# A change to a kernel

A Trainium2 kernel in raw Bass. Each change is traced through the code before it is run; then its result is given, and at the end why.

## The inputs

From the reference program:

~~~python
D_MODEL = 2048
BATCH = 1
SEQ = 256
DEPTH = 1
HEAD_DIM = 128
N_HEADS_FOX = 8
N_HEADS_DIL = 8
DIL_PATTERNS = ((128, 1), (512, 4), (2048, 16))
Q_BLOCK = 128
D_FF = 5632
CONV_WIDTH = 3
EPS = 1e-6
NEG_INF = -1e30
W_FOX = N_HEADS_FOX * HEAD_DIM
W_DIL = N_HEADS_DIL * HEAD_DIM
IN_SPLITS = (W_FOX, W_FOX, W_FOX, N_HEADS_FOX, W_DIL, W_DIL, W_DIL, D_MODEL, D_MODEL)
IN_COLS = sum(IN_SPLITS)
kernel_name = "hybrid_fox_dilated_convffn"
_drawn_inputs = setup_inputs
def setup_inputs(seed: int = 0) -> dict:
    key = jax.random.key(seed)
    ks = jax.random.split(key, 20)
    f32 = jnp.float32
    def nrm(k, shape, scale):
        return jax.random.normal(k, shape, f32) * scale
    return {
        "x": jax.random.normal(ks[0], (BATCH, SEQ, D_MODEL), f32),
        "g_attn": 1.0 + nrm(ks[1], (DEPTH, D_MODEL), 0.02),
        "w_in": nrm(ks[2], (DEPTH, D_MODEL, IN_COLS), D_MODEL ** -0.5),
        "b_forget": 3.0 + nrm(ks[3], (DEPTH, N_HEADS_FOX), 0.5),
        "g_q_fox": 1.0 + nrm(ks[4], (DEPTH, N_HEADS_FOX, HEAD_DIM), 0.02),
        "g_k_fox": 1.0 + nrm(ks[5], (DEPTH, N_HEADS_FOX, HEAD_DIM), 0.02),
        "g_q_dil": 1.0 + nrm(ks[6], (DEPTH, N_HEADS_DIL, HEAD_DIM), 0.02),
        "g_k_dil": 1.0 + nrm(ks[7], (DEPTH, N_HEADS_DIL, HEAD_DIM), 0.02),
        "w_br_fox": nrm(ks[8], (DEPTH, W_FOX, D_MODEL), W_FOX ** -0.5),
        "w_br_dil": nrm(ks[9], (DEPTH, W_DIL, D_MODEL), W_DIL ** -0.5),
        "w_out": nrm(ks[10], (DEPTH, D_MODEL, D_MODEL), D_MODEL ** -0.5),
        "g_ffn": 1.0 + nrm(ks[11], (DEPTH, D_MODEL), 0.02),
        "w_up": nrm(ks[12], (DEPTH, D_MODEL, 2 * D_FF), D_MODEL ** -0.5),
        "w_conv": nrm(ks[13], (DEPTH, CONV_WIDTH, 2 * D_FF), CONV_WIDTH ** -0.5),
        "b_conv": nrm(ks[14], (DEPTH, 2 * D_FF), 0.02),
        "w_down": nrm(ks[15], (DEPTH, D_FF, D_MODEL), D_FF ** -0.5),
    }
def setup_inputs(seed=0):
    import zlib
    import numpy as np
    out = dict(_drawn_inputs(seed))
    spreads = {}
    factors = {'g_attn': 6.108,
     'g_q_fox': 8.0,
     'g_k_fox': 8.0,
     'g_q_dil': 8.0,
     'g_k_dil': 8.0,
     'g_ffn': 3.962,
     'b_conv': 3.969}
    for name, (base, spread) in spreads.items():
        noise = np.random.default_rng([zlib.crc32(name.encode()), seed]).standard_normal(out[name].shape)
        drawn = base * np.exp(spread * noise) if base else spread * noise
        out[name] = __import__('jax').numpy.asarray(drawn.astype(out[name].dtype))
    for name, factor in factors.items():
        out[name] = (out[name] * factor).astype(out[name].dtype)
    return out
~~~

## The kernel

This version passes the check below. Parts that the changes do not touch are left out, as marked.

~~~python
import numpy as np
from contextlib import ExitStack
import concourse.bass as bass
from concourse import mybir
P = 128
SEQ = 256
RT = SEQ // P
DM = 2048
HD = 128
NHEADS = 16
D_FF = 5632
NB = 512
KU = 2
UNIT = KU * NB
UPR = 8
KT = DM // P
RAW_SLOTS = 4
# ... lines 18 to 22 left out
BLOCKS = D_FF // NB
CT = NB // P
RING = 6
QU = 2
HK = KU * QU
# ... lines 28 to 45 left out
    before = 2 * PAIRS if q < QU else 0
# ... lines 47 to 77 left out
GATE_PARTS = ("P3", "P5", "P6")
# ... lines 79 to 104 left out
ROUND_BANKS = ((2, 3), (0, 1), (2, 3))
OUT_BANKS = ((6, 7), (1, 3), (0, 2))
def ffn_units():
# ... lines 108 to 143 left out
    units += [("D", BLOCKS - 2, u) for u in range(LATE - 1, UPR)]
    units += [("D", BLOCKS - 1, u) for u in range(UPR)]
# ... lines 146 to 152 left out
SLOTS = 10
SHIFTED = (14, 15)
def seeded(i):
# ... lines 156 to 161 stand in the diff
    return next((m for m in range(k + 1, len(LOADS)) if slot_of(m) == slot_of(k)), len(LOADS))
def load_count(k):
    before = raw_use(FF_UNIT - 1)[1] if slot_of(k) < RAW_SLOTS else 0
    return before + sum(slot_of(m) == slot_of(k) for m in range(k + 1))
LAST_OWN = ("P5", "P6", "P3", "P1")
# ... lines 167 to 190 left out
def decoder_layer(nc, x, x_t, smalls, consts, w_in, w_fox, w_dil, w_out, w_up, w_down, decay_dram, out):
# ... lines 192 to 200 left out
    w_in_v, w_fox_v, w_dil_v = rows_of(w_in), rows_of(w_fox), rows_of(w_dil)
    w_out_v = rows_of(w_out)
    ctx = ExitStack()
    with ctx:
        def sb(name, shape, dt=f32):
            return ctx.enter_context(nc.sbuf_tensor(name, shape, dt))
        def sem(name):
            return ctx.enter_context(nc.semaphore(name))
        raw = sb("raw", [P, RAW_SLOTS, UNIT])
        raw_x = sb("raw_x", [P, QU, UNIT])
        raw_y = sb("raw_y", [P, QU, UNIT])
        w_hi = sb("w_hi", [P, RING, KU, NB], f32r)
        w_lo = sb("w_lo", [P, RING, KU, NB], f32r)
        act_a = sb("actA", [P, KT * 2 * SEQ], f32r)
        act_b = sb("actB", [P, KT * 2 * SEQ], f32r)
        actA = act_a[:, :].rearrange("p (k s) -> p k s", s=2 * SEQ)
# ... lines 217 to 229 left out
        acc = ctx.enter_context(nc.psum_tensor("acc", [P, 8, 512], f32))
        bank = [acc[:, i, :] for i in range(8)]
# ... lines 232 to 238 left out
        xr = work[:, 4096:8192].rearrange("p (r n) -> p r n", r=RT)
        xt = work[:, 0:4096].rearrange("p (k s) -> p k s", k=KT)
# ... lines 241 to 261 left out
        def gate_part(name, kt):
            if name in GATE_PARTS:
                part = parts_g[:, GATE_PARTS.index(name), kt, :]
                return part[:, 0:P], part[:, P:2 * P]
            if name in ("P1", "P7"):
                part = own[:, ("P1", "P7").index(name), kt, :]
# ... lines 268 to 286 left out
        def last_of(name, k):
            if name in LAST_OWN:
                part = own_more[:, LAST_OWN.index(name), k, :]
# ... lines 290 to 296 left out
        def hidden_of(i):
            return actA[:, 2 * CT:3 * CT, :] if i % 2 else actA[:, 3 * CT:4 * CT, :]
# ... lines 299 to 329 left out
        raw_at = [raw[:, s, :] for s in range(RAW_SLOTS)] + [
# ... lines 331 to 344 left out
        slope = st[:, 64:65]
        lf_keep = st[:, 48:64]
        x_in = [sem(f"x_in{r}") for r in range(RT)]
        xt_in = [sem(f"xt_in{u}") for u in range(UPR)]
        smalls_in, consts_in, wf_in, x_again, out_done = (
            sem("smalls_in"), sem("consts_in"), sem("wf_in"), sem("x_again"), sem("out_done"))
        second_tile = sem("second_tile")
        first_tile, gains_in, tile_high, tile_split, warm_data = (
            sem("first_tile"), sem("gains_in"), sem("tile_high"), sem("tile_split"), sem("warm_data"))
        w_loaded = {s: sem(f"w_loaded{s}") for s in range(SLOTS) if s < RAW_SLOTS or s in FIRST_SLOTS}
        x_loaded = [sem(f"x_loaded{q}") for q in range(QX)]
        y_loaded = [sem(f"y_loaded{q}") for q in range(QX)]
        x_summed = [sem(f"x_summed{q}") for q in range(QX)]
        y_summed = [sem(f"y_summed{q}") for q in range(QX)]
        hi_done, lo_done, used = sem("hi_done"), sem("lo_done"), sem("unit_used")
        sums_x, ms_x, rs_x, rs_x8 = sem("sums_x"), sem("ms_x"), sem("rs_x"), sem("rs_x8")
        h_hi, h_lo, ident_in, pad_done, rs_scaled = (
            sem("h_hi"), sem("h_lo"), sem("ident_in"), sem("pad_done"), sem("rs_scaled"))
# ... lines 363 to 381 left out
        gate_ready, val_ready, tap2, conv_done, silu_done = (
            sem("gate_ready"), sem("val_ready"), sem("tap2"), sem("conv_done"), sem("silu_done"))
# ... lines 384 to 389 left out
        a_ready, a_hi, a_lo, d_added = sem("a_ready"), sem("a_hi"), sem("a_lo"), sem("d_added")
        d_seeded = sem("d_seeded")
# ... lines 392 to 396 left out
        biased, slope_now, warm, row0_done = sem("biased"), sem("slope_now"), sem("warm"), sem("row0_done")
# ... lines 398 to 401 left out
        def _(sp):
            def load(R, u, col):
                n = HEAD_AT[R, u]
                if n == RAW_SLOTS:
                    sp.wait_ge(tile_split, KU)
                elif n > RAW_SLOTS:
                    sp.wait_ge(lo_done, n - RAW_SLOTS)
                s = n % RAW_SLOTS
                sp.dma_start(raw[:, s, :].rearrange("p (k n) -> p k n", k=KU),
                             w_in_v[:, KU * u:KU * u + KU, col:col + NB]).then_inc(w_loaded[s], 16)
# ... lines 412 to 450 left out
            def load_unit(unit):
# ... lines 452 to 455 left out
                elif unit[0] == "D":
# ... lines 457 to 461 left out
                sp.dma_start(to, src).then_inc(w_loaded[s], 16)
            for u in range(UPR):
                k = slice(KU * u, KU * u + KU)
                if u == 0:
                    sp.dma_start(raw[:, 0, 0:NB], w_in_v[:, 0, 0:NB]).then_inc(first_tile, 16)
                    sp.dma_start(xt[:, k, :], x_t[:, k, :]).then_inc(xt_in[0], 16)
# ... lines 468 to 478 stand in the diff
                if u == 3:
                    sp.dma_start(xr[:, 1, :], x_rows[:, 1, :]).then_inc(x_in[1], 16)
            sp.dma_start(smalls_sb[:, S_WC:S_N], smalls[:, S_WC:S_N]).then_inc(smalls_in, 16)
            for u in range(UPR):
                load(2, u, 2048)
# ... lines 484 to 487 left out
            for k in range(RAW_SLOTS):
                sp.wait_ge(lo_done, GATE_UNIT - RAW_SLOTS + k)
                load_gate(k)
            for n, unit in enumerate(GATES, GATE_UNIT):
                if unit[0] != "H":
                    k = GATE_LOAD_AT[unit] + RAW_SLOTS
                    sp.wait_ge(lo_done, n)
# ... lines 495 to 501 left out
                if name == "P5":
                    sp.wait_ge(lo_done, n)
# ... lines 504 to 527 left out
            for n, unit in enumerate(FFN, FF_UNIT):
# ... lines 529 to 535 left out
                if unit == ("S", 1, "P6", 0):
                    sp.wait_ge(lo_done, n)
                    for k in SHIFTED:
                        load_unit(LOADS[next_in_slot(k)])
                if name == "P5":
                    sp.wait_ge(lo_done, n)
                    load_b21(i, q)
                elif name == "P2" and i + 1 < BLOCKS:
                    if fourth_by_transfer(i, q):
                        sp.wait_ge(lo_done, n)
# ... lines 546 to 554 left out
                elif name == "P4" and i + 1 < BLOCKS:
                    sp.wait_ge(lo_done, n)
# ... lines 557 to 559 left out
                        load_b22(FULL, QU)
                    elif i == WHOLE - 1 and q == QX - 2:
                        sp.wait_ge(more_lo, LAST_AT["P5"])
                        load_b22(WHOLE, QX - 1)
# ... lines 564 to 569 stand in the diff
        @block.tensor
        def _(pe):
            def rows_unit(n, act, kts, banks, first, last, row0=None, onto_seed=False):
                pe.wait_ge(lo_done, n)
                s = n % RING
                for r in range(RT):
                    for k, kt in enumerate(kts):
                        a_h = act[:, kt, r * P:(r + 1) * P]
                        a_l = act[:, kt, SEQ + r * P:SEQ + (r + 1) * P]
                        o = banks[r][:, :]
                        nc.tensor.matmul(o, lhsT=a_h, rhs=w_hi[:, s, k, :], start=first and k == 0, stop=False,
                                         skip_group_check=onto_seed)
                        nc.tensor.matmul(o, lhsT=a_h, rhs=w_lo[:, s, k, :], start=False, stop=False,
                                         skip_group_check=onto_seed)
                        mm = nc.tensor.matmul(o, lhsT=a_l, rhs=w_hi[:, s, k, :], start=False,
                                              stop=last and k == KU - 1, skip_group_check=onto_seed)
                    if row0 is not None and r == 0:
                        mm.then_inc(row0, 1)
                mm.then_inc(used, 1)
            def plain_unit(n, act, kts, o0, o1, u0_wait, rows=(0, 1)):
                pe.wait_ge(lo_done, n)
                s = n % RING
                for r in rows:
# ... lines 593 to 595 left out
                    for k, kt in enumerate(kts):
                        a_h = act[:, kt, r * P:(r + 1) * P]
                        a_l = act[:, kt, SEQ + r * P:SEQ + (r + 1) * P]
# ... lines 599 to 602 left out
                        mm = nc.tensor.matmul(o, lhsT=a_l, rhs=w_hi[:, s, k, :], start=False,
# ... lines 604 to 606 left out
            def product_unit(n, name, q, o, first, last):
                pe.wait_ge(lo_done, n)
                s = n % RING
                for k in range(KU):
                    if q == QX - 1:
                        a_h, a_l = last_of(name, k)
                    else:
                        part = part_of(name)[:, KU * q + k, :] if q < QU else more_of(name)[:, k, :]
                        a_h, a_l = part[:, 0:P], part[:, P:2 * P]
# ... lines 616 to 619 left out
                    mm = nc.tensor.matmul(o, lhsT=a_l, rhs=w_hi[:, s, k, :], start=False, stop=last and k == KU - 1,
                                          skip_group_check=True)
                mm.then_inc(used, 1)
            def transpose_block(src, banks, ready):
                for b in range(2):
                    for j in range(2):
                        for r in range(RT):
                            t = nc.tensor.matmul(banks[b][:, j * SEQ + r * P:j * SEQ + (r + 1) * P],
                                                 lhsT=src(r, (2 * b + j) * P), rhs=ident, is_transpose=True,
                                                 start=j == 0 and r == 0, stop=j == 1 and r == RT - 1)
                    t.then_inc(ready, 1)
            def transpose_heads(nth, half):
# ... lines 632 to 634 left out
                for j in range(2):
                    for r in range(RT):
# ... lines 637 to 650 left out
            def attend_values(h, v0, v1):
                pe.wait_ge(pt_copied, h + 1)
                if not (isinstance(h, int) and h == 0):
                    pe.wait_ge(o_lo, h)
                nc.tensor.matmul(bank[6][:, 0:SEQ], lhsT=v0, rhs=prob_t[:, 0:2 * P], start=True, stop=False)
                nc.tensor.matmul(bank[6][:, P:SEQ], lhsT=v1, rhs=prob_t[:, 2 * P:3 * P],
# ... lines 657 to 683 stand in the diff
                    nc.tensor.matmul(bank[7][:, :], lhsT=actB[:, KT - 1, 0:P], rhs=actB[:, KT - 1, :], start=True,
                                     stop=True)
            pe.wait_ge(warm_data, 1)
            keep_warm(WARM_UP)
            turned = {14: (0, 0), 15: (0, 1), 20: (1, 0), 22: (1, 1)}
            for slot, (R, u) in enumerate(HEAD_UNITS):
                banks = [bank[b] for b in ROUND_BANKS[R]]
                if R == 2 and u == 0:
# ... lines 692 to 699 stand in the diff
                    rows_unit(slot, actA, (KU * u, KU * u + 1), banks, u == 0, u == UPR - 1)
                if slot in turned:
                    transpose_heads(turned[slot][0], turned[slot][1])
                if slot == 15:
                    pe.wait_ge(wf_split, 2)
                    pe.wait_ge(pad_done, 1)
                    for kt in range(KT):
                        mm = nc.tensor.matmul(bank[6][:, :], lhsT=wf[:, 16 * kt:16 * kt + P],
                                              rhs=actA[:, kt, :], start=kt == 0, stop=kt == KT - 1)
                    mm.then_inc(fa_ready, 1)
# ... lines 710 to 716 left out
                if slot == 17:
                    pe.wait_ge(fa_out, 1)
                    for r in range(RT):
                        for n in range(2):
                            col = SEQ * n + r * P
                            mm = nc.tensor.matmul(bank[5][:, 8 * r:8 * r + 8], lhsT=fa_t[:, col:col + P],
                                                  rhs=smalls_sb[0:16, S_SEL:S_SEL + 8],
                                                  start=n == 0, stop=n == 1)
                    mm.then_inc(fa_rows, 1)
            def gate_product(n, c, name, q):
# ... lines 727 to 747 left out
                for k in range(KU):
                    kt = KU * q + k
                    a_h, a_l = gate_part(name, kt)
# ... lines 751 to 755 left out
                    mm = nc.tensor.matmul(o, lhsT=a_l, rhs=w_hi[:, s, k, :], start=False, stop=kt == HK - 1,
                                          skip_group_check=True)
                mm.then_inc(used, 1)
            def gate_plain(n, c, side, j):
# ... lines 760 to 767 left out
                for r, o in enumerate((bank[second_bank], bank[0]) if side else (bank[first_bank], bank[3])):
                    if side and r and j == 0:
                        pe.wait_ge(g_u0, c + 1)
                    for k in range(KU):
                        kt = 2 * HK + KU * j + k
                        a_h = actA[:, kt, r * P:(r + 1) * P]
                        a_l = actA[:, kt, SEQ + r * P:SEQ + (r + 1) * P]
# ... lines 775 to 778 left out
                        mm = nc.tensor.matmul(o, lhsT=a_l, rhs=w_hi[:, s, k, :], start=False, stop=kt == KT - 1,
# ... lines 780 to 856 left out
            for c in range(3):
                banks = [bank[b] for b in OUT_BANKS[c]]
# ... lines 859 to 920 left out
            def plain_up(n, i, side, j, rows=(0, 1)):
                if i == 0 and side == 1 and j % 2 == 0:
                    pe.wait_ge(plain_lo, j // 2 + 1)
                kt = KU * (2 * quarters(i) + j)
                o0, o1 = (bank[1], bank[0]) if side else (bank[2], bank[3])
                act = actA if kt < 3 * CT else actB
# ... lines 927 to 933 stand in the diff
                if u == 0:
                    pe.wait_ge(a_lo, i + 1)
                if u % 2 == 0:
                    if i == BLOCKS - 2 and c == 2:
                        pe.wait_ge(c12_done, BLOCKS)
# ... lines 939 to 956 stand in the diff
                    if unit == ("D", BLOCKS - 2, LATE - 1):
                        turn_val(BLOCKS - 1)
                    elif unit[2] == LATE and unit[1] < BLOCKS - 2:
# ... lines 960 to 969 left out
                if unit[0] == "O":
                    u = unit[2]
                    rows_unit(n, actA, (KU * u, KU * u + 1), bank[6:8], u == 0, u == UPR - 1)
# ... lines 973 to 986 left out
        def _(act):
            def high(n):
# ... lines 989 to 1105 left out
            def last_high(name):
# ... lines 1107 to 1110 left out
                if name == "P7":
                    act.wait_ge(used, AT["U", FULL, 0, 0] + 1)
                nc.scalar.activation(last_half(name, 0), fp32_last[name], ACT.Copy,
# ... lines 1114 to 1117 left out
            def scaled_high(u):
                act.wait_ge(xt_in[u], 16)
                for kt in (KU * u, KU * u + 1):
                    nc.scalar.activation(actA[:, kt, 0:SEQ], xt[:, kt, :], ACT.Copy,
                                         scale=smalls_sb[:, S_GATT + kt:S_GATT + kt + 1]).then_inc(h_hi, 1)
            def first_high(kt):
                act.wait_ge((first_tile, w_loaded[0])[kt], 16)
                nc.scalar.activation(w_hi[:, 0, kt, :], raw[:, 0, kt * NB:(kt + 1) * NB], ACT.Copy)\
                    .then_inc(tile_high, 1)
# ... lines 1127 to 1130 left out
            act.wait_ge(second_tile, 16)
            nc.scalar.activation(w_hi[:, 1, 0, :], raw[:, 1, 0:NB], ACT.Copy).then_inc(tile_high, 1)
            act.wait_ge(w_loaded[1], 16)
            nc.scalar.activation(w_hi[:, 1, 1, :], raw[:, 1, NB:2 * NB], ACT.Copy).then_inc(hi_done, 1)
# ... lines 1135 to 1141 stand in the diff
                if u == 3:
                    act.dma_start(smalls_sb[:, 0:S_GATT], smalls[:, 0:S_GATT]).then_inc(ident_in, 16)
                    act.dma_start(smalls_sb[:, S_GFFN:S_WC], smalls[:, S_GFFN:S_WC]).then_inc(ident_in, 16)
            turned = {11: (0, 0), 12: (0, 1), 20: (1, 0), 22: (1, 1)}
            def turned_copy(g, which, half):
# ... lines 1147 to 1149 left out
                for jj in range(2):
                    head = 2 * half + jj
                    col = S_GQK + 4 * nth + head
                    t = nc.scalar.activation(dst[:, head, :], bank[7][:, jj * SEQ:(jj + 1) * SEQ],
                                             ACT.Copy, scale=smalls_sb[:, col:col + 1])
                t.then_inc(qkt_done, 1)
            def values_out(g, banks):
                for r in range(RT):
                    t = nc.scalar.activation(v_of(g)[:, r, :], banks[r], ACT.Copy, scale=xrs[:, r:r + 1])
                t.then_inc(act_evac, 1)
            for slot in range(3 * UPR):
                high(slot + RING)
# ... lines 1162 to 1167 left out
                if slot in (8, 15, 23):
                    R = (8, 15, 23).index(slot)
                    banks = [bank[b] for b in ROUND_BANKS[R]]
# ... lines 1171 to 1359 left out
            def running_sum(n, unit):
# ... lines 1361 to 1381 left out
                elif unit == ("S", i, "P2", QX - 1) and i >= WHOLE:
                    act.wait_ge(used, n + 1)
                    act.wait_ge(val_ready, i)
                    nc.scalar.activation(val[0], bank[2][:, :], ACT.Copy, scale=xrs2[:, 0:1]).then_inc(c11_done, 1)
                elif unit == ("U", i, 0, plain_units(i) - 1):
                    act.wait_ge(used, n + 1)
                    if i:
                        act.wait_ge(val_ready, i)
                    nc.scalar.activation(val[0], bank[2][:, :], ACT.Copy, scale=xrs2[:, 0:1]).then_inc(c11_done, 1)
                elif unit == ("U", i, 1, plain_units(i) - 1):
                    act.wait_ge(used, n + 1)
                    if i == 0:
                        act.wait_ge(rs_x, 2)
                    nc.scalar.activation(gate[1], bank[0][:, :], ACT.Copy, scale=xrs2[:, 1:2]).then_inc(u1_copied, 1)
            def seed_down(i, c):
# ... lines 1397 to 1399 left out
                else:
                    act.wait_ge(d_added, 8 * i + 2 * c)
                nc.scalar.activation(acc[:, 5:7, :], xr[:, :, c * NB:(c + 1) * NB], ACT.Copy).then_inc(d_seeded, 1)
            def down_out(n, unit):
                kind, i = unit[0], unit[1]
                if kind != "D" or unit[2] % 2 == 0:
                    return
                c = unit[2] // 2
                if seeded(i):
                    act.wait_ge(used, n + 1)
                    nc.scalar.activation(xr[:, :, c * NB:(c + 1) * NB], acc[:, 5:7, :], ACT.Copy).then_inc(d_added, RT)
# ... lines 1411 to 1416 stand in the diff
                if unit == ("U", 1, 1, 0):
                    seed_down(0, 0)
                if unit == ("S", 0, "P5", QU - 1):
# ... lines 1420 to 1425 left out
                if unit == ("S", 1, "P6", 1):
                    high(n - 1 + RING)
                if unit != ("S", 1, "P6", 0):
                    high(n + RING)
# ... lines 1430 to 1434 left out
                if unit[0] == "D":
                    if unit == ("D", BLOCKS - 2, LATE - 1):
                        newest_tap(BLOCKS - 1, 1)
                    elif unit == ("D", BLOCKS - 2, LATE):
# ... lines 1439 to 1443 left out
                    elif unit == ("D", FULL - 1, 3):
# ... lines 1445 to 1491 left out
        def _(dve):
            def low(n):
                if n >= UNITS:
                    return
                if GATE_UNIT <= n < BR_UNIT and GATES[n - GATE_UNIT][0] == "H":
                    _, c, name, q = GATES[n - GATE_UNIT]
                    src = raw_x[:, q, :] if name in ("P1", "P5", "P2") else raw_y[:, q, :]
                elif n < FF_UNIT:
                    src = raw[:, raw_use(n)[0], :]
                elif FFN[n - FF_UNIT][0] != "S":
                    src = raw_at[slot_of(LOAD_AT[FFN[n - FF_UNIT]])]
                else:
                    _, i, name, q = FFN[n - FF_UNIT]
                    src = (x_at if name in ("P1", "P5", "P2") else y_at)[q]
                dve.wait_ge(hi_done, n)
                nc.vector.tensor_tensor(w_lo[:, n % RING, :, :], src.rearrange("p (k n) -> p k n", k=KU),
                                        w_hi[:, n % RING, :, :].bitcast(f32), ALU.subtract).then_inc(lo_done, 1)
                if (GATE_UNIT <= n < BR_UNIT and GATES[n - GATE_UNIT][2] == "P2"
                        or n >= FF_UNIT and FFN[n - FF_UNIT][2] == "P2" and not fourth_by_transfer(i, q)):
                    dve.wait_ge(lo_done, n)
                    nc.vector.tensor_tensor(y_at[q], y_at[q], x_at[q], ALU.add).then_inc(y_added[q], 1)
                elif (n >= FF_UNIT and FFN[n - FF_UNIT][2] == "P7"
                      or GATE_UNIT <= n < BR_UNIT and GATES[n - GATE_UNIT][2] == "P7"):
                    dve.wait_ge(lo_done, n)
                    nc.vector.tensor_tensor(y_at[q], y_at[q], x_at[q], ALU.add).then_inc(y_added[q], 1)
# ... lines 1517 to 1562 left out
            def part_low(name):
                dve.wait_ge(part_hi, PART_AT[name])
                hi, lo, part = part_of(name)[:, :, 0:P].bitcast(f32), part_of(name)[:, :, P:2 * P], fp32_part[name]
# ... lines 1566 to 1576 left out
            def more_low(name):
                dve.wait_ge(more_hi, PART_AT[name])
                hi, lo, part = more_of(name)[:, :, 0:P].bitcast(f32), more_of(name)[:, :, P:2 * P], fp32_more[name]
# ... lines 1580 to 1594 left out
            def last_low(name):
                dve.wait_ge(more_hi, LAST_AT[name])
                hi, lo, part = last_half(name, 0).bitcast(f32), last_half(name, 1), fp32_last[name]
# ... lines 1598 to 1602 left out
            def make_last():
# ... lines 1604 to 1610 left out
                nc.vector.tensor_tensor(n4, e12, n2, ALU.subtract).then_inc(more_made, 1)
            def make_sums():
                n1, n2, s3, n4 = (fp32_part[name] for name in ("P5", "P6", "P7", "P3"))
                dve.wait_ge(x2t_done, 8)
                nc.vector.tensor_tensor(n1, a21, a22, ALU.subtract).then_inc(part_made, 1)
                dve.wait_ge(part_made, 1)
                nc.vector.tensor_tensor(n2, a11, n1, ALU.subtract).then_inc(part_made, 1)
                nc.vector.tensor_tensor(s3, a11, a21, ALU.subtract).then_inc(part_made, 1)
                dve.wait_ge(part_made, 3)
                nc.vector.tensor_tensor(n4, a12, n2, ALU.subtract).then_inc(part_made, 1)
            def scaled_lows(u):
                for kt in (KU * u, KU * u + 1):
                    dve.wait_ge(h_hi, kt + 1)
                    scaled_low((actA[:, kt, SEQ:2 * SEQ], actA[:, kt, 0:SEQ]), kt, xt[:, kt, :], S_GATT, h_lo)
            def first_low(kt):
                dve.wait_ge(tile_high, kt + 1)
                nc.vector.tensor_tensor(w_lo[:, 0, kt, :], raw[:, 0, kt * NB:(kt + 1) * NB],
                                        w_hi[:, 0, kt, :].bitcast(f32), ALU.subtract).then_inc(tile_split, 1)
# ... lines 1629 to 1632 left out
            dve.wait_ge(tile_high, KU + 1)
            nc.vector.tensor_tensor(w_lo[:, 1, 0, :], raw[:, 1, 0:NB], w_hi[:, 1, 0, :].bitcast(f32),
                                    ALU.subtract).then_inc(tile_split, 1)
            dve.wait_ge(hi_done, 1)
            nc.vector.tensor_tensor(w_lo[:, 1, 1, :], raw[:, 1, NB:2 * NB], w_hi[:, 1, 1, :].bitcast(f32),
                                    ALU.subtract).then_inc(lo_done, 1)
# ... lines 1639 to 1645 stand in the diff
            def normalise(nth, rows):
                dve.wait_ge(rs_ready, nth + 1)
                nc.vector.tensor_tensor(rs8x, rs8, xrs8, ALU.mult).then_inc(rs_scaled, 1)
                dve.wait_ge(rs_scaled, nth + 1)
                for r in range(RT):
# ... lines 1651 to 1655 left out
            def whole(m, at, r):
                nc.vector.tensor_tensor(h_of[m], gate_quarter(at, r, 0).bitcast(f32),
                                        gate_quarter(at, r, 1).bitcast(f32), ALU.add).then_inc(h_made, 1)
            def quarters(slot):
                x11, x21, x22, x12 = h_of
                if slot == 8:
                    dve.wait_ge(h_hi, KT)
                    dve.wait_ge(h_lo, KT)
# ... lines 1664 to 1670 left out
                elif slot == 12:
                    dve.wait_ge(h_made, 4)
                    nc.vector.tensor_tensor(x22, x21, x22, ALU.subtract).then_inc(h_made, 1)
# ... lines 1674 to 1682 left out
                elif slot in (18, 19, 20):
                    name, part, n_hi = {18: ("P5", x22, 1), 19: ("P6", x11, 2), 20: ("P3", x12, 3)}[slot]
# ... lines 1685 to 1796 left out
            def fox_part(c):
                dve.wait_ge(used, BR_UNIT + 4 * c + 4)
                dve.wait_ge(g_sig, 2 * c + 2)
                for r in range(RT):
                    part = ga[:, r, c * NB:(c + 1) * NB]
                    t = nc.vector.tensor_tensor(part, bank[br_banks(c)[r]], part, ALU.mult)
                t.then_inc(fox_merged, 1)
            def dil_part(c):
                dve.wait_ge(used, BR_UNIT + 16 + 4 * c + 4)
                for r in range(RT):
                    part = gb[:, r, c * NB:(c + 1) * NB]
# ... lines 1808 to 1836 left out
            def add_x2(n, c, banks):
                dve.wait_ge(used, n + 1)
                for r in range(RT):
                    part = xr[:, r, c * NB:(c + 1) * NB]
# ... lines 1841 to 1859 left out
            def x2_norm():
                dve.wait_ge(x2_sq, 8)
                nc.vector.tensor_reduce(out=xss, in_=ssp.rearrange("p (r c) -> p r c", r=RT), axis=AX.X,
                                        op=ALU.add).then_inc(sums_x, 1)
                dve.wait_ge(sums_x, 3)
                nc.vector.tensor_scalar(xms, xss, 1.0 / DM, EPS, ALU.mult, ALU.add).then_inc(ms_x, 1)
            def older_tap(i, side, tap):
# ... lines 1867 to 1873 left out
                for j in range(CT):
                    t = nc.vector.scalar_tensor_tensor(
                        out=conv[:, j, lag:SEQ], in0=bank[(4, 7)[j // 2]][:, (j % 2) * SEQ:(j % 2 + 1) * SEQ - lag],
                        scalar=smalls_sb[:, S_WC + 88 * tap + ct + j:S_WC + 88 * tap + ct + j + 1],
                        in1=conv[:, j, lag:SEQ], op0=ALU.mult, op1=ALU.add)
                t.then_inc(tap1 if tap else conv_done, 1)
            def hidden(i):
                dve.wait_ge(silu_done, i + 1)
                dve.wait_ge(conv_done, 2 * i + 2)
                nc.vector.tensor_tensor(silu, conv, silu, ALU.mult).then_inc(a_ready, 1)
            def hidden_low(i):
                dve.wait_ge(a_hi, i + 1)
                nc.vector.tensor_tensor(hidden_of(i)[:, :, SEQ:2 * SEQ], silu, hidden_of(i)[:, :, 0:SEQ].bitcast(f32),
# ... lines 1887 to 1893 stand in the diff
                if row0:
                    dve.wait_ge(row0_done, 1)
# ... lines 1896 to 1905 stand in the diff
            def empty_banks(n, unit):
                kind, i = unit[0], unit[1]
                if kind == "D" and unit[2] % 2 == 1:
                    if not seeded(i):
# ... lines 1910 to 1913 left out
                elif unit == ("D", i, 0) and WHOLE <= i + 1 < BLOCKS:
                    dve.wait_ge(u0_copied, i + 2)
                    result(bank[1][:, :], xrs2[:, 0:1], gate[0], c12_done)
                elif unit == ("S", i, "P4", QX - 1) and i >= WHOLE:
                    dve.wait_ge(used, n + 1)
                    dve.wait_ge(v_copied, i + 1)
                    result(bank[3][:, :], xrs2[:, 1:2], val[1], c21_done)
                elif unit == ("D", i, 0) and 0 < i + 1 < FULL:
                    dve.wait_ge(u1_copied, i + 2)
                    result(bank[3][:, :], nrs2[:, 1:2], gate[1], c22_done)
                elif unit == ("U", i, 1, plain_units(i) - 1):
                    dve.wait_ge(used, n + 1)
# ... lines 1926 to 1932 left out
                elif unit == ("U", 0, 0, 2) or unit == ("U", i, 0, plain_units(i) - 1) and i:
                    dve.wait_ge(used, AT["U", i, 0, plain_units(i) - 1] + 1)
# ... lines 1935 to 2101 left out
        at = slice(n * P, (n + 1) * P)
# ... lines 2103 to 2107 left out
def kernel(x, g_attn, w_in, b_forget, g_q_fox, g_k_fox, g_q_dil, g_k_dil, w_br_fox, w_br_dil, w_out, g_ffn,
# ... lines 2109 to 2125 left out
    x_t = np.ascontiguousarray(np.asarray(x)[0].T.reshape(KT, P, SEQ).transpose(1, 0, 2))
# ... lines 2127 to 2141 left out
~~~

## The check

Each version is built for the chip and then run in the instruction-level simulator with its race detector on. The run must end, and the outputs must be finite and agree with the reference within bounds. A version can fail by a data race, a semaphore race, a deadlock, NaN or inf, wrong values, a read of memory that it has not written, or a refusal by the build. The simulator fills memory that was never written with NaN and refuses most reads of bytes that still belong to an earlier tile.

## Change 1, to the kernel above

~~~diff
--- before.py
+++ after.py
@@ -156,6 +156,7 @@
     return 0 <= i < BLOCKS - 2
 def seeds_before(i, c):
     return 4 * i + c
+LAST_SEED = 4 * (BLOCKS - 2) + 1
 def slot_of(k):
     return FIRST_SLOTS[k % len(FIRST_SLOTS)]
 def next_in_slot(k):
@@ -468,11 +469,14 @@
                     sp.dma_start(raw[:, 0, NB:2 * NB], w_in_v[:, 1, 0:NB]).then_inc(w_loaded[0], 16)
                     sp.dma_start(raw[:, 1, 0:NB], w_in_v[:, 0, 1024:1024 + NB]).then_inc(second_tile, 16)
                     sp.dma_start(raw[:, 1, NB:2 * NB], w_in_v[:, 1, 1024:1024 + NB]).then_inc(w_loaded[1], 16)
+                elif u == 1:
+                    sp.dma_start(xt[:, k, :], x_t[:, k, :]).then_inc(xt_in[u], 16)
+                    sp.dma_start(raw[:, 2, 0:NB], w_in_v[:, 2, 0:NB]).then_inc(first_tile, 16)
+                    sp.dma_start(raw[:, 2, NB:2 * NB], w_in_v[:, 3, 0:NB]).then_inc(w_loaded[2], 16)
+                    load(1, 1, 1024)
                 else:
                     sp.dma_start(xt[:, k, :], x_t[:, k, :]).then_inc(xt_in[u], 16)
                     load(0, u, 0)
-                    if u == 1:
-                        load(1, 1, 1024)
             sp.dma_start(xr[:, 0, :], x_rows[:, 0, :]).then_inc(x_in[0], 16)
             for u in range(2, UPR):
                 load(1, u, 1024)
@@ -564,6 +568,8 @@
             for c in range(4):
                 for r in range(RT):
                     sp.wait_ge(d_added, 8 * (BLOCKS - 1) + 2 * c + r + 1)
+                    if c == 3 and r == 1:
+                        sp.wait_ge(d_seeded, LAST_SEED + 1)
                     sp.dma_start(out_rows[:, r, c * NB:(c + 1) * NB], xr[:, r, c * NB:(c + 1) * NB])\
                         .then_inc(out_done, 16)
             sp.wait_ge(out_done, 16 * 4 * RT)
@@ -657,27 +663,33 @@
                                  start=False, stop=True).then_inc(o_ready, 1)
             def first_unit(banks):
                 for kt in range(KU):
-                    pe.wait_ge(tile_split, kt + 1)
+                    pe.wait_ge(tile_high, kt + 1)
+                    pe.wait_ge(h_hi, kt + 1)
+                    for r in range(RT):
+                        a_h = actA[:, kt, r * P:(r + 1) * P]
+                        nc.tensor.matmul(banks[r][:, :], lhsT=a_h, rhs=w_hi[:, 0, kt, :], start=kt == 0, stop=False)
+                        if r == 0:
+                            pe.wait_ge(tile_split, kt + 1)
+                        nc.tensor.matmul(banks[r][:, :], lhsT=a_h, rhs=w_lo[:, 0, kt, :], start=False, stop=False)
+                    pe.wait_ge(h_lo, kt + 1)
+                    for r in range(RT):
+                        a_l = actA[:, kt, SEQ + r * P:SEQ + (r + 1) * P]
+                        mm = nc.tensor.matmul(banks[r][:, :], lhsT=a_l, rhs=w_hi[:, 0, kt, :], start=False, stop=False)
+                mm.then_inc(used, 1)
+            def halves_unit(n, u, banks):
+                for k in range(KU):
+                    if k == 0:
+                        pe.wait_ge(tile_split, KU + n)
+                    else:
+                        pe.wait_ge(lo_done, n)
+                    kt = KU * u + k
                     pe.wait_ge(h_lo, kt + 1)
                     for r in range(RT):
                         a_h = actA[:, kt, r * P:(r + 1) * P]
                         a_l = actA[:, kt, SEQ + r * P:SEQ + (r + 1) * P]
-                        nc.tensor.matmul(banks[r][:, :], lhsT=a_h, rhs=w_hi[:, 0, kt, :], start=kt == 0, stop=False)
-                        nc.tensor.matmul(banks[r][:, :], lhsT=a_h, rhs=w_lo[:, 0, kt, :], start=False, stop=False)
-                        mm = nc.tensor.matmul(banks[r][:, :], lhsT=a_l, rhs=w_hi[:, 0, kt, :], start=False, stop=False)
-                mm.then_inc(used, 1)
-            def second_unit(banks):
-                for kt in range(KU):
-                    if kt == 0:
-                        pe.wait_ge(tile_split, KU + 1)
-                    else:
-                        pe.wait_ge(lo_done, 1)
-                    for r in range(RT):
-                        a_h = actA[:, kt, r * P:(r + 1) * P]
-                        a_l = actA[:, kt, SEQ + r * P:SEQ + (r + 1) * P]
-                        nc.tensor.matmul(banks[r][:, :], lhsT=a_h, rhs=w_hi[:, 1, kt, :], start=kt == 0, stop=False)
-                        nc.tensor.matmul(banks[r][:, :], lhsT=a_h, rhs=w_lo[:, 1, kt, :], start=False, stop=False)
-                        mm = nc.tensor.matmul(banks[r][:, :], lhsT=a_l, rhs=w_hi[:, 1, kt, :], start=False, stop=False)
+                        nc.tensor.matmul(banks[r][:, :], lhsT=a_h, rhs=w_hi[:, n, k, :], start=kt == 0, stop=False)
+                        nc.tensor.matmul(banks[r][:, :], lhsT=a_h, rhs=w_lo[:, n, k, :], start=False, stop=False)
+                        mm = nc.tensor.matmul(banks[r][:, :], lhsT=a_l, rhs=w_hi[:, n, k, :], start=False, stop=False)
                 mm.then_inc(used, 1)
             def keep_warm(count):
                 for _ in range(count):
@@ -692,8 +704,8 @@
                     pe.wait_ge(qn_done, 1)
                 if slot == 0:
                     first_unit(banks)
-                elif slot == 1:
-                    second_unit(banks)
+                elif slot < 3:
+                    halves_unit(slot, u, banks)
                 else:
                     if R == 0:
                         pe.wait_ge(h_lo, KU * u + 2)
@@ -927,7 +939,7 @@
                 plain_unit(n, act, (kt, kt + 1), o0[:, :], o1[:, :], i + 1 if side and j == 0 else 0, rows)
             def down_pair(i, c):
                 at = 4 * (i - BLOCKS + 2) + c
-                pairs = {2: (0, 1), 3: (2, 3), 4: (5, 6), 5: (0, 1), 6: (2, 3), 7: (4, 7)}.get(at, (5, 6))
+                pairs = {2: (0, 1), 3: (2, 3), 4: (4, 7), 5: (0, 1), 6: (2, 3)}.get(at, (5, 6))
                 return bank[pairs[0]], bank[pairs[1]]
             def down_unit(n, i, u):
                 c = u // 2
@@ -939,18 +951,21 @@
                         pe.wait_ge(u1_copied, BLOCKS)
                     elif i == BLOCKS - 2 and c == 3:
                         pe.wait_ge(c21_done, BLOCKS)
+                    elif i == BLOCKS - 1 and c == 0:
+                        pe.wait_ge(conv_done, 2 * BLOCKS)
                     elif i == BLOCKS - 1 and c < 3:
                         pe.wait_ge(d_added, 8 * i - 4 + 2 * c)
                     elif i == BLOCKS - 1:
-                        pe.wait_ge(conv_done, 2 * BLOCKS)
+                        pe.wait_ge(d_seeded, LAST_SEED)
                     elif seeded(i):
                         pe.wait_ge(d_seeded, seeds_before(i, c) + 1)
                     elif i or c:
                         pe.wait_ge(d_added, 8 * i + 2 * c)
                 last = i == BLOCKS - 1 and u == UPR - 1
                 k = KU * (u % 2)
-                rows_unit(n, hidden_of(i), (k, k + 1), down_pair(i, c), u % 2 == 0 and not seeded(i), u % 2 == 1,
-                          row0_done if last else None, seeded(i))
+                onto_seed = seeded(i) or i == BLOCKS - 1 and c == 3
+                rows_unit(n, hidden_of(i), (k, k + 1), down_pair(i, c), u % 2 == 0 and not onto_seed, u % 2 == 1,
+                          row0_done if last else None, onto_seed)
             for n, unit in enumerate(FFN, FF_UNIT):
                 if unit[0] == "D":
                     down_unit(n, unit[1], unit[2])
@@ -1135,7 +1150,10 @@
             for u in range(1, UPR - 2):
                 scaled_high(u)
                 if u == 1:
-                    high(2)
+                    act.wait_ge(first_tile, 32)
+                    nc.scalar.activation(w_hi[:, 2, 0, :], raw[:, 2, 0:NB], ACT.Copy).then_inc(tile_high, 1)
+                    act.wait_ge(w_loaded[2], 16)
+                    nc.scalar.activation(w_hi[:, 2, 1, :], raw[:, 2, NB:2 * NB], ACT.Copy).then_inc(hi_done, 1)
                     high(3)
                 elif u < 4:
                     high(u + 2)
@@ -1411,6 +1429,13 @@
                 following = (i, c + 1) if c < 3 else (i + 1, 0)
                 if seeded(following[0]):
                     seed_down(*following)
+                elif unit == ("D", BLOCKS - 1, 1):
+                    act.wait_ge(d_added, 8 * (BLOCKS - 1))
+                    nc.scalar.activation(acc[:, 5:7, :], xr[:, :, 3 * NB:4 * NB], ACT.Copy).then_inc(d_seeded, 1)
+                elif unit == ("D", BLOCKS - 1, UPR - 1):
+                    act.wait_ge(used, n + 1)
+                    nc.scalar.activation(xr[:, 1, 3 * NB:3 * NB + SEQ], bank[6][:, 0:SEQ], ACT.Copy)\
+                        .then_inc(d_seeded, 1)
             for n, unit in enumerate(FFN, FF_UNIT):
                 running_sum(n, unit)
                 down_out(n, unit)
@@ -1639,7 +1664,12 @@
             for u in range(1, UPR - 2):
                 scaled_lows(u)
                 if u == 1:
-                    low(2)
+                    dve.wait_ge(tile_high, KU + 2)
+                    nc.vector.tensor_tensor(w_lo[:, 2, 0, :], raw[:, 2, 0:NB], w_hi[:, 2, 0, :].bitcast(f32),
+                                            ALU.subtract).then_inc(tile_split, 1)
+                    dve.wait_ge(hi_done, 2)
+                    nc.vector.tensor_tensor(w_lo[:, 2, 1, :], raw[:, 2, NB:2 * NB], w_hi[:, 2, 1, :].bitcast(f32),
+                                            ALU.subtract).then_inc(lo_done, 1)
                     low(3)
                 elif u < 4:
                     low(u + 2)
@@ -1887,7 +1917,7 @@
                                         ALU.subtract).then_inc(a_lo, 1)
             def down_banks(i, c):
                 at = 4 * (i - BLOCKS + 2) + c
-                pairs = {2: (0, 1), 3: (2, 3), 4: (5, 6), 5: (0, 1), 6: (2, 3), 7: (4, 7)}.get(at, (5, 6))
+                pairs = {2: (0, 1), 3: (2, 3), 4: (4, 7), 5: (0, 1), 6: (2, 3)}.get(at, (5, 6))
                 return bank[pairs[0]], bank[pairs[1]]
             def add_down(n, i, c):
                 row0 = i == BLOCKS - 1 and c == 3
@@ -1896,10 +1926,15 @@
                 else:
                     dve.wait_ge(used, n + 1)
                 for r in range(RT):
+                    part = xr[:, r, c * NB:(c + 1) * NB]
+                    o = down_banks(i, c)[r]
                     if row0 and r == 1:
                         dve.wait_ge(used, n + 1)
-                    part = xr[:, r, c * NB:(c + 1) * NB]
-                    nc.vector.tensor_tensor(part, down_banks(i, c)[r][:, :], part, ALU.add).then_inc(d_added, 1)
+                        nc.vector.tensor_copy(part[:, SEQ:NB], o[:, SEQ:NB]).then_inc(d_added, 1)
+                    elif row0:
+                        nc.vector.tensor_copy(part, o).then_inc(d_added, 1)
+                    else:
+                        nc.vector.tensor_tensor(part, o, part, ALU.add).then_inc(d_added, 1)
             def result(o, scale, part, done):
                 nc.vector.scalar_tensor_tensor(out=part, in0=o, scalar=scale, in1=part, op0=ALU.mult, op1=ALU.add)\
                     .then_inc(done, 1)
~~~

### Trace

1. The hunks in order:
   - `LAST_SEED = 4 * (BLOCKS - 2) + 1` is 37.
   - SP, u == 1: the load of unit 2 becomes two DMAs into `raw[:, 2, ...]`, counted on `first_tile` and `w_loaded[2]`; `load(1, 1, 1024)` follows.
   - SP, output: the store of c = 3, r = 1 also waits for `d_seeded` 38.
   - PE, head: `first_unit` waits on `tile_high`, `h_hi`, `tile_split` and `h_lo` separately; `halves_unit` serves slots 1 and 2.
   - PE, down: pair (4, 7) moves to block 10 c = 0, and c = 3 takes banks (5, 6) on a seed.
   - ACT, head: unit 2's high half is written by tile, counted on `tile_high` and `hi_done`.
   - ACT, tail: banks 5 and 6 are seeded after D(10, 1), and half of bank 6 is copied out after D(10, 7).
   - DVE, head: unit 2's low half by tile, counted on `tile_split` and `lo_done`.
   - DVE, tail: the pair table matches PE's; the last group uses `tensor_copy` in place of an add.

2. Does tile-wise `w_hi` writing keep its counts? ACT raises `tile_high` to 1 and 2 in `first_high`, to 3 for unit 1, and to 4 for unit 2. PE waits for 1 and 2 in `first_unit`. DVE waits for `KU + 1` = 3 and `KU + 2` = 4. Every increment comes from ACT in order, so each threshold names one write.

3. `tile_split` goes 1, 2 (`first_low`), 3 (unit 1), 4 (unit 2). `halves_unit` waits `KU + n`, which is 3 for n = 1 and 4 for n = 2; its second tile waits for `lo_done` 1 or 2. SP's reload of raw slot 0 still waits for 2, when both halves of unit 0 are split. The reload of slot 2 as unit 6 waits for `lo_done` 2; the first tile's subtract precedes that subtract on strict-FIFO DVE. The raw reuse closes.

4. `first_unit` now starts before the low parts exist. Its first matmul reads `w_hi[:, 0, kt, :]` and `actA[:, kt, ...]`, covered by `tile_high` kt + 1 and `h_hi` kt + 1. `w_lo` is read after `tile_split` kt + 1, and `a_l` after `h_lo` kt + 1. For r = 1 the earlier wait on the same PE queue holds. In `halves_unit`, slot 2 has u = 1, kt = 2 and 3, so `start=kt == 0` is false and the sum from unit 0 continues. Slot 1 has kt = 0 first, so it starts its own banks.

5. Next the DMA semaphores. SP at u = 0 issues `raw[:, 0, 0:NB]` with `.then_inc(first_tile, 16)`. Then come the printed `xt`, `raw[:, 0, NB:2 * NB]` and two `raw[:, 1, ...]` loads. At u = 1 it issues `xt`, then `raw[:, 2, 0:NB]` with `.then_inc(first_tile, 16)`. No `sp.wait_ge` stands on those lines. Both `first_tile` DMAs can therefore be in flight together.

6. Who waits on it? ACT's `first_high(0)` does `act.wait_ge((first_tile, w_loaded[0])[kt], 16)`, so it waits for 16. Later ACT waits for 32 before the high half of unit 2. Can 16 be reached without all of the first DMA? The Trainium skill's page "DMA: Bandwidth & Descriptors" says a DMA's 16 increments come from engines that finish independently, that completion is not FIFO per issuing engine, and that two in-flight DMAs sharing one semaphore can meet a wait before the earlier one has landed. For example, 15 increments of the first and 1 of the second give 16 while a share of `raw[:, 0, 0:NB]` is missing. ACT would then convert stale bytes.

7. Does anything hold the second DMA back until ACT has passed its wait for 16? The only candidate is a wait on SP, and none stands between them; the first guarded loads, in `load`, come at n ≥ 4. The wait for 32 is sound because it asks for the total. The wait for 16 is not: increments of two unordered DMAs can meet it. `second_tile` is a separate name, and `w_loaded[0]` is reused only behind the `tile_split` wait, so these neighbours lack the overlap. This is a semaphore race at the start of the run, on every schedule's ordering graph.

8. The down seed: is 37 right? Blocks 0 to 8 are seeded with four each, 36 in all. The seed after D(10, 1) makes 37, which PE awaits before D(10, 6). The closing ACT copy makes 38, which SP awaits. That copy follows `used` n + 1, so 37 cannot be confused with it.

9. Are banks 5 and 6 free? Block 9 has at = 0 and 1 in (5, 6), then (0, 1) and (2, 3). ACT waits for `d_added` 80, when all of block 9 is added. Block 10 uses (4, 7), (0, 1), (2, 3), then (5, 6). PE's c = 0 waits for `conv_done` 22, after the last printed reads of 4 and 7; c = 1 and 2 wait for `d_added` 78 and 80. Matmuls without a start add onto the seed where bits are set; block 9 c = 1 left them set in both banks.

10. Can ACT's wait for 80 hang? DVE makes that count from D(9, 7), before D(10, 1)'s work, and the only high half after this wait is a later unit's. No cycle appears in the printed lines.

11. The split copy: DVE reads `o[:, SEQ:NB]` of bank 6 after `used` n + 1, and ACT reads `bank[6][:, 0:SEQ]` after the same `used` n + 1. Nothing orders the two. The columns are disjoint but bank and quadrants are the same. The Trainium skill's page "PSUM — Partial Sum Buffer" counts ScalarE and VectorE reads of one bank and quadrant at once as a collision, disjoint columns included. This is a second fault, at the very end of the run.

12. Weighing: the reused `first_tile` comes with the opening loads and does not depend on which order the data lands for its two unordered DMAs to be able to meet one wait. The bank 6 overlap comes only after the final matmul. The forecast is a semaphore race on `first_tile`, with the bank conflict as the later alternative.

Verdict before the run: it fails with a semaphore race (chance of passing: 8 in 100).

### Result

The version failed with a semaphore race.

~~~text
SemaphoreRace: Activation (I-8021) waits for semaphore $116 first_tile >= 16, which can be met by SP (I-52) (incremented it to 16) and also by SP (I-58) (incremented it to 32): on hardware the wait may pass after either.
~~~

## Trying a fix

Steps 5 to 7 found this: I-52 loads `raw[:, 0, 0:NB]`, I-58 loads `raw[:, 2, 0:NB]`, and I-8021 is `first_high(0)`. Here each load gets its own semaphore. Step 11's overlap on bank 6 is also closed, by one wait that keeps the split.

~~~diff
--- before.py
+++ after.py
@@ -351,4 +351,5 @@
             sem("smalls_in"), sem("consts_in"), sem("wf_in"), sem("x_again"), sem("out_done"))
         second_tile = sem("second_tile")
+        third_tile = sem("third_tile")
         first_tile, gains_in, tile_high, tile_split, warm_data = (
             sem("first_tile"), sem("gains_in"), sem("tile_high"), sem("tile_split"), sem("warm_data"))
@@ -472,5 +473,5 @@
                 elif u == 1:
                     sp.dma_start(xt[:, k, :], x_t[:, k, :]).then_inc(xt_in[u], 16)
-                    sp.dma_start(raw[:, 2, 0:NB], w_in_v[:, 2, 0:NB]).then_inc(first_tile, 16)
+                    sp.dma_start(raw[:, 2, 0:NB], w_in_v[:, 2, 0:NB]).then_inc(third_tile, 16)
                     sp.dma_start(raw[:, 2, NB:2 * NB], w_in_v[:, 3, 0:NB]).then_inc(w_loaded[2], 16)
                     load(1, 1, 1024)
@@ -1151,5 +1152,5 @@
                 scaled_high(u)
                 if u == 1:
-                    act.wait_ge(first_tile, 32)
+                    act.wait_ge(third_tile, 16)
                     nc.scalar.activation(w_hi[:, 2, 0, :], raw[:, 2, 0:NB], ACT.Copy).then_inc(tile_high, 1)
                     act.wait_ge(w_loaded[2], 16)
@@ -1434,4 +1435,5 @@
                     nc.scalar.activation(acc[:, 5:7, :], xr[:, :, 3 * NB:4 * NB], ACT.Copy).then_inc(d_seeded, 1)
                 elif unit == ("D", BLOCKS - 1, UPR - 1):
+                    act.wait_ge(d_added, 8 * BLOCKS)
                     act.wait_ge(used, n + 1)
                     nc.scalar.activation(xr[:, 1, 3 * NB:3 * NB + SEQ], bank[6][:, 0:SEQ], ACT.Copy)\
~~~

Each semaphore now counts one DMA, so a wait for 16 names one load. The ACT wait for `d_added` 88 follows the DVE copy from bank 6, which needs nothing from ACT's last copy, so it adds no cycle. The risks are the semaphore total, one higher than before, and a fault in the left-out uses of banks 5 and 6 that spoils the new seed. The printed orderings hold, so a pass is likely. Chance of passing: 84 in 100.

The patched version passed the check.

The pass confirms that giving the later load `third_tile` removes the reported race; the patched version was not run on a chip. This cures the fault and gives up no overlap of the loads. The forecast's "Each semaphore now counts one DMA" is too wide: `out_done` still counts eight stores. The `d_added` 88 wait was not tested alone; the copy stays divided, but its two reads of bank 6 no longer overlap. Ordering the second load after ACT's first wait would also serve.

## Why change 1 failed

A wait for at least a count names one transfer where no other increment can help to meet it; an increment that the wait did not count is safe when it is ordered after the wait, or after the increments that the wait counted. The result's message applies this rule. Before the change a single printed DMA raised `first_tile`. A chip could be harmed too: `first_high(0)` could convert bytes that have not arrived.

The trace in hindsight. The forecast was right, and steps 5 to 7 decided it. The result settles the `first_tile` doubt only. Step 11's second fault was not run to a report: the one try mended both, so the patched version's pass does not show whether the check would have refused the shared bank. Step 2 leans on left-out lines for the calls of `first_high`, step 4 for `HEAD_UNITS`, and steps 9 and 10 for parts of the FFN loops.

To carry over. When a change adds a second DMA to an existing semaphore, recheck the older waits on it as well as the new one: a wait for the first 16 is unsafe unless the second DMA's increments are ordered after that wait, or after the first DMA's 16 increments.
